# Two gated feed-forward layers around a two-branch convolutional mixer with meta tokens

A Trainium2 kernel in raw Bass, and a series of changes to it. Each change is traced through the code, then its result is given.

The sync engine streams weight blocks through a ring of four `raw` slots; the scalar engine rounds each block to a high part, the vector engine subtracts to get the low part, and the tensor engine forms three products per chunk in PSUM. `raw_loaded`, `hi_ready`, `lo_ready` and `block_used` order that ring, and `emptied` counts what has been read out of PSUM: chunks of `x_tok` at the start, two to a bank, and banks afterwards. At the start the tensor engine transposes `x_tok` two chunks at a time into banks 4 to 6, raising `x_turned` by 2 per pair, and each pair is copied into `res`. The scalar and vector `operand` functions turn `res` into `x_hi` and `x_lo`, counted by `xhi_ready` and `xlo_ready`. In the last phase the token rows lie on partitions, each group of `last_group` accumulates in two banks of its own, and the residual of every group but the last is transposed into the next group's banks, copied to `o_tok` and added; the last group's residual is added in PSUM through the doubled identity.

## The inputs

The reference program's inputs, by name, type and shape:

~~~text
x: float32 [1, 256, 2048]
meta_tokens: float32 [16, 2048]
ffn1_norm: float32 [1, 2048]
ffn1_w_gate: float32 [1, 2048, 5632]
ffn1_w_up: float32 [1, 2048, 5632]
ffn1_w_down: float32 [1, 5632, 2048]
mix_norm: float32 [1, 2048]
w_in: float32 [1, 2048, 5120]
b_in: float32 [1, 5120]
conv_sc_w: float32 [1, 3, 1024]
conv_cf_w: float32 [1, 31, 1024]
conv_cf_b: float32 [1, 1024]
ln_cf_g: float32 [1, 1024]
ln_cf_b: float32 [1, 1024]
w_out: float32 [1, 2048, 2048]
ffn2_norm: float32 [1, 2048]
ffn2_w_gate: float32 [1, 2048, 5632]
ffn2_w_up: float32 [1, 2048, 5632]
ffn2_w_down: float32 [1, 5632, 2048]
final_norm: float32 [2048]
~~~

## The kernel

This version passes the check below. Parts that the changes do not touch are left out, as marked.

~~~python
from contextlib import ExitStack
import concourse.bass as bass
from concourse import mybir
ALU = mybir.AluOpType
ACT = mybir.ActivationFunctionType
F32 = mybir.dt.float32
F32R = mybir.dt.float32r
P = 128
EPS = 1e-6
BLOCK = 1024
RING = 4
BANK = 512
SET = 4
def build(nc, x, meta_tokens, ffn1_norm, ffn1_w_gate, ffn1_w_up, ffn1_w_down, mix_norm, w_in, b_in,
          conv_sc_w, conv_cf_w, conv_cf_b, ln_cf_g, ln_cf_b, w_out,
          ffn2_norm, ffn2_w_gate, ffn2_w_up, ffn2_w_down, final_norm, out):
    D = x.shape[2]
    SEQ = x.shape[1]
    META = meta_tokens.shape[0]
    T = META + SEQ
    FF = ffn1_w_gate.shape[2]
    KD = D // P
    KF = FF // P
    DS = conv_sc_w.shape[2]
    KS = DS // P
    SCW = conv_sc_w.shape[1]
    CFW = conv_cf_w.shape[1]
    PAD = CFW - 1 - META
    HALVES = SEQ // P
    ALL = slice(0, T)
    KEPT = slice(META, T)
    G_FF = KF // 2
    G_D = KD // SET
    G_MIX = KS // 2
    G_B = KS // SET
    N_GU = 2 * KD // 4
    N_DOWN = KF // 2
    N_B = KD // 2
    N_OUT = KS // 2
# ... lines 40 to 50 left out
    with ExitStack() as ctx:
        def sb(name, shape, dt=F32):
            return ctx.enter_context(nc.sbuf_tensor(name, shape, dt))
        def sem(name):
            return ctx.enter_context(nc.semaphore(name))
        ps = ctx.enter_context(nc.psum_tensor("ps", [P, 2 * SET, BANK], F32))
        ROW_BLOCK, BUFFER = T, 4 * T
# ... lines 58 to 81 left out
        x_sums, meta_sum = tok[:, 0:3, :].rearrange("p s h -> p h s"), tok[:, 3, 0:1]
        def at(name, offset, shape, dt=F32):
            return nc.alloc_sbuf_tensor_at(name, shape, dt, offset=offset)
        sum_hi = at("sum_hi", sq_at, [P, T], F32R)
# ... lines 86 to 89 left out
        x2_lo = at("x2_lo", x_at + 0 + 4 * KD * SEQ, [P, KD, SEQ], F32R)
        def weights(name, rows, pitch, shift):
            n = BLOCK // rows
            lead = shift(0) % 32 // 4
# ... lines 94 to 98 left out
        NEAR = SEQ + -(-(SCW - 1) // 4) * 4
# ... lines 100 to 113 left out
        def block_weights(phase, g, i):
            s = slot(phase, g, i)
            if phase in ("gu1", "ag"):
                both = w_rows if isinstance(g, int) and g == 0 else w_class[i // 2]
            elif phase == "down1":
                a, b = down_rows[i]
                both = w_same[a % 4] if b == a + 4 else w_next[a % 4]
            elif phase == "b":
                both = w_kept[b_rows[i][0] % 4]
            else:
                both = w_class[0] if phase in ("cv", "gu2") else w_same[0]
            return both[0][s], both[1][s]
        def raw_rows(phase, s):
            return raw[s][:, :].rearrange("p (c n) -> p c n", c=4 if phase in ("gu1", "ag", "cv", "gu2") else 2)
        o_tok = at("o_tok", x_at, [P, HALVES, D])
        gain_tok = at("gain_tok", x_at + 4 * HALVES * D, [P, D])
        sq_tok = at("sq_tok", x_at + 4 * (HALVES + 1) * D, [P, HALVES, BANK])
        a1_hi = at("a_hi", a_at, [P, KF, T], F32R)
        a1_lo = at("a_lo", a_at + 4 * KF * T, [P, KF, T], F32R)
        a2_both = at("a2_both", a_at + 64, [P, 2, KF, SEQ], F32R)
        a_of = {"gu1": (a1_hi, a1_lo),
                "gu2": (a2_both[:, 0, :, :], a2_both[:, 1, :, :])}
        x_tok = at("x_tok", a_at, [P, HALVES, D])
        m_rows = at("m_rows", a_at + 4 * HALVES * D, [P, HALVES, P])
        par_rows = at("par_rows", a_at + 4 * (HALVES + 1) * D, [P, 4, P])
        gain_rows = at("gain_rows", a_at + 4 * (HALVES + 1) * D + 16 * P, [KD, P])
        tile_bytes = 4 * SEQ
        mix_at = a_at + 0
        y_both = at("y_both", mix_at, [P, 2, 2 * KS, SEQ], F32R)
        y_hi, y_lo = y_both[:, 0, :, :], y_both[:, 1, :, :]
        y_f = at("y_f", mix_at + 4 * KS * tile_bytes, [P, KS, SEQ])
        cs = at("cs", mix_at + 5 * KS * tile_bytes, [P, KS, SEQ])
# ... lines 146 to 152 left out
        PRODUCTS = 6
# ... lines 154 to 164 left out
        def param(name, i):
            if name == "ffn1":
                return gain1[:, i:i + 1]
            return par[:, 0, row0[name] + i:row0[name] + i + 1]
        def bias_in(i):
            return par[:, 1, i:i + 1]
        def cf_tap(k, c):
            row = k * KS + c
            return par[:, 2 + row // P, row % P:row % P + 1]
# ... lines 174 to 202 left out
        last_var_sum, last_var = sem("last_var_sum"), sem("last_var")
        last_sd = sem("last_sd")
        last_newton = [sem(f"last_newton{h}") for h in range(HALVES)]
        ysc_ready, ysc_hi, ysc_lo = sem("ysc_ready"), sem("ysc_hi"), sem("ysc_lo")
        ln_mean_done, ln_mu_set, centred = sem("ln_mean_done"), sem("ln_mu_set"), sem("centred")
        ln_sq, ln_var_sum, ln_var_done = sem("ln_sq"), sem("ln_var_sum"), sem("ln_var_done")
        ln_folded, gain_halved = sem("ln_folded"), sem("gain_halved")
        ln_var, ln_sd, ln_newton, normed = sem("ln_var"), sem("ln_sd"), sem("ln_newton"), sem("normed")
        ycf_ready, ycf_hi, ycf_lo = sem("ycf_ready"), sem("ycf_hi"), sem("ycf_lo")
        o_scaled, o_scaled_s, stored = sem("o_scaled"), sem("o_scaled_s"), sem("stored")
        sums_begun = sem("sums_begun")
        ident_doubled = sem("ident_doubled")
        res_turned, res_copied, res_added = sem("res_turned"), sem("res_copied"), sem("res_added")
        def before_block(phase, g, i):
            return block0[phase] + i + n_blocks[phase] * g
        def slot(phase, g, i):
            return (n_blocks[phase] * g + i) % RING if isinstance(g, int) else i % RING
        def turn(phase, g, i):
            if isinstance(g, int):
                return (block0[phase] + n_blocks[phase] * g + i) // RING
            return (block0[phase] + i) // RING + n_blocks[phase] // RING * g
        def banks_before(phase, g):
            return KD + SET * group0[phase] + SET * g
        def previous(phase, g):
            if not isinstance(g, int) or g > 0:
                return phase, g - 1
            return (before[phase], n_groups[before[phase]] - 1) if phase in before else ("", 0)
# ... lines 230 to 254 left out
        def tokens(phase):
            return slice(T - width[phase], T)
        STEPS = CFW - 1
# ... lines 258 to 266 left out
        def steps_after(phase, b):
            if phase not in spread or b >= len(spread[phase]):
                return []
            q = first_step[phase] + sum(spread[phase][:b])
            return [(*divmod(i, STEPS), i) for i in range(q, min(q + spread[phase][b], STEPS * KS // 2))]
        out_pieces = [slice(g * BANK, (g + 1) * BANK) for g in range(G_D)]
        wide_pieces = [slice(g * 2 * BANK, (g + 1) * 2 * BANK) for g in range(G_D // 2)]
        HALF_BLOCK = slice(0, 2), slice(2, 4)
        block = ctx.enter_context(nc.Block())
        @block.sync
        def _(sp):
            def load_meta():
                for h in range(HALVES):
                    meta_half = meta_tokens[:, h * (D // 2):(h + 1) * (D // 2)]
                    sp.dma_start(m_rows[:, h, :],
                                 meta_half.rearrange("t (c p) -> c t p", p=P)).then_inc(meta_loaded, 16)
            def load_x(i):
                cols = slice(i * (D // 4), (i + 1) * (D // 4))
                sp.dma_start(x_tok[:, :, cols],
                             x[0, :, cols].rearrange("(h p) d -> p h d", p=P)).then_inc(x_loaded[i], 16)
            def load_first(src):
                dst = raw[0][:, :].rearrange("p (c n) -> p c n", c=4)
                for half in range(2):
                    sp.dma_start(dst[:, 2 * half:2 * half + 2, :],
                                 src[:, 2 * half:2 * half + 2, :]).then_inc(first_loaded[half], 16)
                    if half == 0:
                        load_meta()
            def load(phase, g, i, src, n):
                ahead, s = before_block(phase, g, i), slot(phase, g, i)
                if not isinstance(ahead, int) or ahead >= RING:
                    sp.wait_ge(lo_ready, ahead - (RING - 1))
                sp.dma_start(raw[s][:, :].rearrange("p (c n) -> p c n", n=n), src).then_inc(raw_loaded[s], 16)
            def paired(phase, wa, wb, col_a, col_b):
                rows = [w.rearrange("(q c p) n -> q p c n", c=4, p=P) for w in (wa, wb)]
                every_fourth = [w.rearrange("(c q p) n -> q p c n", q=4, p=P) for w in (wa, wb)]
                def body(g, parity):
                    for i in range(n_blocks[phase]):
                        if phase == "gu1" and isinstance(g, int) and g == 0:
                            for q in {0: (0,), 2: (1,), 4: (2, 3)}.get(i, ()):
                                load_x(q)
                        apart = phase in ("gu1", "ag") and not (isinstance(g, int) and g == 0)
                        src = (every_fourth if apart else rows)[i % 2][
                            i // 2, :, :, bass.ds(g * 256 + (col_a, col_b)[i % 2], 256)]
                        if phase == "gu1" and isinstance(g, int) and g == 0 and i == 0:
                            load_first(src)
                        else:
                            load(phase, g, i, src, 256)
                over_groups(sp, phase, body)
            def single(phase, w, first_row):
                rows = w.rearrange("(k c p) n -> k p c n", c=2, p=P)
                def body(g, parity):
                    for i in range(n_blocks[phase]):
                        load(phase, g, i, rows[first_row // (2 * P) + i, :, :, bass.ds(g * 512, 512)], 512)
                        if phase == "down2" and g == 0 and i == RING:
                            sp.wait_ge(block_used, block0["down2"])
                            sp.dma_start(gain_tok[:, :], final_norm.unsqueeze(0).broadcast_to([P, D])
                                         ).then_inc(gain_spread, 16)
# ... lines 324 to 341 left out
            for i, cols in enumerate((out_pieces[0], out_pieces[-1])):
                sp.wait_ge(o_scaled, SET + i + 1)
                sp.dma_start(out[0, P:2 * P, cols], o_tok[:, 1, cols]).then_inc(stored, 16)
            sp.wait_ge(stored, 16 * 6)
        @block.gpsimd
        def _(pool):
            pool.memset(ident[:, :], 0.0).then_inc(ident_zero, 1)
            pool.wait_ge(ident_zero, 1)
            pool.affine_select(out=ident[:, :], in_=ident[:, :], compare_op=ALU.not_equal, fill=1.0, base=0,
                               pattern=[[-1, P]], channel_multiplier=1).then_inc(ident_set, 1)
            pool.wait_ge(x_loaded[1], 16)
            for name, src, n in rows0:
                pool.dma_start(par_rows[row0[name]:row0[name] + n, 0, :],
                               src.rearrange("(r p) -> r p", p=P)).then_inc(par_loaded, 16)
            pool.dma_start(par_rows[row0["sc_w"]:n_rows[0], 0, :],
                           conv_sc_w[0].rearrange("k (c p) -> (k c) p", p=P)).then_inc(par_loaded, 16)
            pool.dma_start(par_rows[0:n_rows[1], 1, :],
                           b_in[0].rearrange("(r p) -> r p", p=P)).then_inc(par_loaded, 16)
            taps = conv_cf_w[0].rearrange("k (c p) -> (k c) p", p=P)
            pool.dma_start(par_rows[0:P, 2, :], taps[0:P, :]).then_inc(par_loaded, 16)
            pool.dma_start(par_rows[0:n_rows[3], 3, :], taps[P:P + n_rows[3], :]).then_inc(par_loaded, 16)
            pool.wait_ge(res_turned, HALVES * (G_D - 1))
            pool.affine_select(out=ident[:, :], in_=ident[:, :], compare_op=ALU.not_equal, fill=2.0, base=0,
                               pattern=[[-1, P]], channel_multiplier=1).then_inc(ident_doubled, 1)
        @block.tensor
        def _(pe):
            def turn_pair(q):
                if q % 2 == 0:
                    pe.wait_ge(x_loaded[q // 2], 16)
                if q >= 3:
                    pe.wait_ge(emptied, 2 * (q - 2))
                for c in (2 * q, 2 * q + 1):
                    for h in range(HALVES):
                        at_col = c % 2 * SEQ + h * P
                        m = pe.transpose(ps[:, 4 + q % 3, at_col:at_col + P], x_tok[:, h, c * P:(c + 1) * P],
                                         ident[:, :])
                m.then_inc(x_turned, 2)
            def start_between(i):
                if i in (0, 1, 3):
                    for q in {0: (2, 3), 1: (4, 5), 3: (6, 7)}[i]:
                        turn_pair(q)
                if i == 5:
                    pe.wait_ge(par_loaded, 16 * (len(rows0) + 4))
                    pe.wait_ge(emptied, KD)
                    for s in range(4):
                        pe.transpose(ps[:, 4, s * P:s * P + n_rows[s]], par_rows[0:n_rows[s], s, :],
                                     ident[0:n_rows[s], 0:n_rows[s]]).then_inc(par_turned, 1)
            pe.wait_ge(ones_set, 1)
            def keep_warm(n):
                for _ in range(n):
                    pe.matmul(ps[:, 0, 0:P], ones[:, :], ones[:, :], start=True, stop=True)
            keep_warm(7)
            pe.wait_ge(ident_set, 1)
            pe.wait_ge(gain_loaded, 16)
            pe.transpose(ps[:, 3, 0:KD], gain_rows[:, :], ident[0:KD, 0:KD]).then_inc(gain_turned, 1)
            keep_warm(3)
            turn_pair(0)
            pe.wait_ge(meta_loaded, 16 * HALVES)
            for h in range(HALVES):
                m = pe.transpose(ps[:, 7, h * P:(h + 1) * P], m_rows[:, h, :], ident[:, :])
            m.then_inc(meta_turned, 1)
            turn_pair(1)
            keep_warm(4)
            def product(bank, n, w_high, w_low, act_high, act_low, first, last):
                dst = ps[:, bank, 0:n]
                pe.matmul(dst, w_high, act_high, start=first, stop=False)
                pe.matmul(dst, w_high, act_low, start=False, stop=False)
                return pe.matmul(dst, w_low, act_high, start=False, stop=last)
            def start_group(phase, g):
                if phase != "gu1" or not isinstance(g, int) or g > 0:
                    pe.wait_ge(emptied, banks_before(phase, g) - SET)
            def start_block(phase, g, i):
                pe.wait_ge(lo_ready, before_block(phase, g, i) + 1)
            def sum_over_partitions(dst, toks):
                pe.matmul(dst, ones_r[:, :], sum_hi[:, toks], start=True, stop=False)
                return pe.matmul(dst, ones_r[:, :], sum_lo[:, toks], start=False, stop=True)
            def square_sums(norm, phase):
                pe.wait_ge(sum_low, nth_sum[norm])
                sum_over_partitions(ps[:, 7, 0:width[phase]], tokens(phase)).then_inc(stats_done[norm], 1)
                pe.wait_ge(stats_done[norm], 1)
            def paired(phase, norm):
                toks = tokens(phase)
                def body(g, parity):
                    first_group = isinstance(g, int) and g == 0
                    start_group(phase, g)
                    if norm and isinstance(g, int) and g == 1:
                        pe.wait_ge(var_ready[norm], 1)
                        if norm == "start":
                            pe.wait_ge(par_ready, 4)
                    for i in range(n_blocks[phase]):
                        s = slot(phase, g, i)
                        opening = norm == "start" and first_group
                        if opening and i == 0:
                            pe.wait_ge(first_lo, 1)
                        else:
                            start_block(phase, g, i)
                        w_hi, w_lo = block_weights(phase, g, i)
                        for j, c in ([(j, c) for j in range(2) for c in range(4)] if phase in ("cv", "gu2")
                                     else [(j, c) for c in range(4) for j in range(2)]):
                                k = i // 2 + 4 * c if phase in ("gu1", "ag") and not first_group else 4 * (i // 2) + c
                                if norm and first_group and i % 2 == 0 and j == 0:
                                    pe.wait_ge(xlo_ready[norm], k + 1)
                                if opening and i == 0 and c == 2 and j == 0:
                                    start_block(phase, g, i)
                                cols = slice(j * P, (j + 1) * P)
                                bank = SET * parity + 2 * (i % 2) + j
                                moving = ((x2_hi[:, k, :], x2_lo[:, k, :]) if phase == "gu2"
                                          else (x_hi[:, k, toks], x_lo[:, k, toks]))
                                m = product(bank, width[phase], w_hi[:, c, cols], w_lo[:, c, cols],
                                            *moving, k == 0, k == KD - 1)
                        m.then_inc(block_used, 1)
                        if norm and first_group and i == (6 if norm == "start" else 3):
                            square_sums(norm, phase)
                        if norm == "start" and first_group:
                            start_between(i)
                over_groups(pe, phase, body)
            def pairs_group(phase, g, row_pairs, high, low):
                toks = tokens(phase)
                start_group(phase, g)
                for i, rows in enumerate(row_pairs):
# ... lines 462 to 465 left out
                    for c, k in enumerate(rows):
                        for j in range(SET):
                            cols = slice(j * P, (j + 1) * P)
                            m = product(SET * (g % 2) + j, width[phase], w_hi[:, c, cols], w_lo[:, c, cols],
                                        high[:, k, toks], low[:, k, toks], i == 0 and c == 0,
                                        i == len(row_pairs) - 1 and c == 1)
                    m.then_inc(block_used, 1)
            def single_group(phase, g, parity, high, low, first_k, toks, n_k, ready, per_block, extra=None):
                start_group(phase, g)
                for i in range(n_blocks[phase]):
# ... lines 476 to 480 left out
                    for j in range(SET):
                        for c in range(2):
                            k = 2 * i + c
                            cols = slice(j * P, (j + 1) * P)
                            m = product(SET * parity + j, width[phase], w_hi[:, c, cols], w_lo[:, c, cols],
                                        high[:, first_k + k, toks], low[:, first_k + k, toks],
                                        k == 0, k == n_k - 1)
                    m.then_inc(block_used, 1)
                    if extra:
                        extra(n_blocks[phase] * g + i)
            def last_group(g):
                if g == 0:
                    pe.wait_ge(emptied, banks_before("gu2", G_FF - 1))
                else:
                    pe.wait_ge(res_copied, HALVES * g)
                def half_block(i, h):
                        s = slot("down2", g, i)
                        toks = slice(h * P, (h + 1) * P)
                        dst = ps[:, HALVES * g + h, :]
                        for c in range(2):
                            k = 2 * i + c
                            w_high, w_low = (w[:, c, :] for w in block_weights("down2", g, i))
                            a_hi, a_lo = a_of["gu2"]
                            pe.matmul(dst, a_hi[:, k, toks], w_high, start=k == 0, stop=False)
                            pe.matmul(dst, a_lo[:, k, toks], w_high, start=False, stop=False)
                            m = pe.matmul(dst, a_hi[:, k, toks], w_low, start=False, stop=k == KF - 1)
                        return m
                split = N_DOWN - RING if g == G_D - 1 else N_DOWN
                for i in range(split):
                    start_block("down2", g, i)
                    if g == 0:
                        pe.wait_ge(alo_ready["gu2"], i + 1)
                    for h in range(HALVES):
                        m = half_block(i, h)
                    m.then_inc(block_used, 1)
                    if i == N_DOWN // 2 and g < G_D - 1:
                        if g == 0:
                            pe.wait_ge(emptied, banks_before("down2", 0))
                        for h in range(HALVES):
                            for j in range(SET):
                                m = pe.transpose(ps[:, HALVES * (g + 1) + h, j * P:(j + 1) * P],
                                                 res[:, SET * g + j, META + h * P:META + (h + 1) * P], ident[:, :])
                            m.then_inc(res_turned, 1)
                    if i == N_DOWN // 2 and g == G_D - 1:
                        pe.wait_ge(ident_doubled, 1)
                        for h in range(HALVES):
                            for j in range(SET):
                                pe.matmul(ps[:, HALVES * g + h, j * P:(j + 1) * P],
                                          res[:, SET * g + j, META + h * P:META + (h + 1) * P], ident[:, :],
                                          start=False, stop=False)
                if split < N_DOWN:
                    for h in range(HALVES):
                        for i in range(split, N_DOWN):
                            if h == 0:
                                start_block("down2", g, i)
                            m = half_block(i, h)
                        m.then_inc(tile_done, 1)
            def layernorm_sums(b):
                if b == 6:
                    pe.wait_ge(sum_low, nth_sum["ln_mean"])
                    pe.wait_ge(emptied, banks_before("out_sc", 1))
                    sum_over_partitions(ps[:, 0, SEQ:2 * SEQ], slice(0, SEQ)).then_inc(ln_mean_done, 1)
                    pe.wait_ge(ln_mean_done, 1)
                if b == 10:
                    pe.wait_ge(sum_low, nth_sum["ln_var"])
                    pe.wait_ge(emptied, banks_before("out_sc", 2))
                    sum_over_partitions(ps[:, SET, SEQ:2 * SEQ], slice(0, SEQ)).then_inc(ln_var_done, 1)
                    pe.wait_ge(ln_var_done, 1)
                if b == 7:
# ... lines 550 to 557 left out
            for g in range(G_B):
                pairs_group("b", g, b_rows, x_hi, x_lo)
            pe.wait_ge(block_used, block0["out_sc"])
            for g in range(G_D):
                single_group("out_sc", g, g % 2, y_hi, y_lo, 0, slice(0, SEQ), KS,
                             ysc_lo, lambda i: i + 1, layernorm_sums)
            for g in range(G_D):
                single_group("out_cf", g, g % 2, y_hi, y_lo, KS, slice(0, SEQ), KS,
                             ycf_lo, lambda i: i // 2 + 1)
            paired("gu2", "out_cf")
            for g in range(G_D):
                last_group(g)
        @block.scalar
        def _(act):
            act.dma_start(gain_rows[0:KD, :], ffn1_norm[0].rearrange("(r p) -> r p", p=P)).then_inc(gain_loaded, 16)
            def high(phase, g, i):
                s = slot(phase, g, i)
                act.wait_ge(raw_loaded[s], 16 * turn(phase, g, i) + (16 if s else 0))
                ahead = before_block(phase, g, i)
                if not isinstance(ahead, int) or ahead >= RING:
                    act.wait_ge(block_used, ahead - (RING - 1))
                act.activation(block_weights(phase, g, i)[0], raw_rows(phase, s), ACT.Copy).then_inc(hi_ready, 1)
            def operand(phase, norm, t):
                toks = tokens(phase)
                act.wait_ge(emptied, 2 * (t // 2) + 2 if norm == "start" else banks_before(norm, 0) + t + 1)
                dst = x2_hi[:, t, :] if phase == "gu2" else x_hi[:, t, toks]
                act.activation(dst, res[:, t, toks], ACT.Copy,
                               scale=param(gain_of[norm], t)).then_inc(xhi_ready[norm], 1)
            def square(phase, norm, t):
                toks = tokens(phase)
                if t >= 2:
                    act.wait_ge(sum_ready[norm], t - 1)
                act.activation(sq[:, t % 2, toks], res[:, t, toks], ACT.Square).then_inc(sq_ready[norm], 1)
            def token_squares(g, h):
                if g < G_D - 1:
                    act.wait_ge(res_added, HALVES * g + h + 1)
                    act.activation(sq_tok[:, h, :], o_tok[:, h, out_pieces[g]], ACT.Square,
                                   accum_out=tok_sums[:, h, g:g + 1]).then_inc(sums_set, 1)
# ... lines 596 to 598 left out
            def residual(b):
                g, i = divmod(b, N_DOWN)
                if i == N_DOWN // 2 + RING and g < G_D - 1:
                    for h in range(HALVES):
                        act.wait_ge(res_turned, HALVES * g + h + 1)
                        act.activation(o_tok[:, h, out_pieces[g]], ps[:, HALVES * (g + 1) + h, :],
                                       ACT.Copy).then_inc(res_copied, 1)
            def root(norm, phase):
                act.wait_ge(var_ready[norm], 1)
                act.activation(step[:, 1, tokens(phase)], step[:, 0, tokens(phase)],
                               ACT.Sqrt).then_inc(sd_ready[norm], 1)
            def finish(now, phase, g, at_step):
                read = banks_before(phase, g) if phase else 0
                if phase in ("gu1", "gu2"):
                    w = width[phase]
                    if at_step == 0:
                        act.wait_ge(emptied, read + 2)
                        act.activation(t1[:, :, 0:w], t1[:, :, 0:w], ACT.Silu).then_inc(silu_ready[phase], 1)
                    if at_step == 1:
                        act.wait_ge(prod_ready[phase], g + 1)
                        act.activation(a_of[phase][0][:, bass.ds(2 * g, 2), 0:w], t2[:, :, 0:w],
                                       ACT.Copy).then_inc(ahi_ready[phase], 1)
                if phase == "down1" and at_step < 2:
                    for j in (0, 1) if at_step == 0 else (2, 3):
# ... lines 623 to 631 left out
                if phase == "ag" and at_step == 0:
                    act.wait_ge(emptied, read + 4)
                    for j in range(2):
                        act.activation(t2[:, j, :], t2[:, j, :], ACT.Sigmoid,
                                       bias=bias_in(4 * KS + 2 * g + j)).then_inc(sig_ready, 1)
                if phase == "cv" and at_step == 0:
                    act.wait_ge(emptied, read + 2)
                    for j in range(2):
                        act.activation(t1[:, j, 0:NEAR], t1[:, j, 0:NEAR], ACT.Identity,
# ... lines 641 to 652 left out
                if phase == "b" and at_step == 0:
                    for c in range(SET * g, SET * (g + 1), 2):
                        act.wait_ge(ysc_ready, c + 2)
                        act.activation(y_hi[:, c:c + 2, :], y_f[:, c:c + 2, :], ACT.Copy).then_inc(ysc_hi, 1)
            def conv_products(phase, b):
                for pair, n, q in steps_after(phase, b):
# ... lines 659 to 666 left out
                    if n < STEPS - 1:
                        if q >= PRODUCTS:
                            act.wait_ge(cf_step, q - PRODUCTS + 1)
                        for c in tiles:
                            act.activation(tap_product[:, q % PRODUCTS, c % 2, :], z[:, c, 2 + n:2 + n + SEQ],
                                           ACT.Copy, scale=cf_tap(2 + n, c)).then_inc(cf_product, 1)
            def layernorm(b):
                if b == 10:
# ... lines 675 to 680 left out
                if b in (16, 18):
# ... lines 682 to 684 left out
                    for c in range(half.start, half.stop):
                        act.activation(y_f[:, c, :], zc[:, c, :], ACT.Silu, scale=param("ln_g", c),
                                       bias=param("ln_b", c)).then_inc(ycf_ready, 1)
                    act.wait_ge(ycf_ready, half.stop)
                    act.activation(y_hi[:, KS + half.start:KS + half.stop, :], y_f[:, half, :],
                                   ACT.Copy).then_inc(ycf_hi, 1)
            def square_x(h, half):
                act.wait_ge(x_loaded[2 * half + 1], 16)
                act.activation(t12[:, :, :].rearrange("p a t -> p (a t)")[:, 0:D // 2],
                               x_tok[:, h, half * (D // 2):(half + 1) * (D // 2)], ACT.Square,
                               accum_out=x_sums[:, h, half:half + 1]).then_inc(x_squared, 1)
            act.wait_ge(gain_turned, 1)
            act.activation(gain1[:, :], ps[:, 3, 0:KD], ACT.Copy).then_inc(gain_ready, 1)
            act.wait_ge(gain_ready, 1)
            act.wait_ge(first_loaded[0], 16)
            act.activation(w_rows[0][0][:, HALF_BLOCK[0], :], raw_rows("gu1", 0)[:, HALF_BLOCK[0], :],
                           ACT.Copy).then_inc(first_hi, 1)
            act.wait_ge(meta_ready, 1)
            for t in (0, 1):
                operand("gu1", "start", t)
            act.wait_ge(first_loaded[1], 16)
            act.activation(w_rows[0][0][:, HALF_BLOCK[1], :], raw_rows("gu1", 0)[:, HALF_BLOCK[1], :],
                           ACT.Copy).then_inc(hi_ready, 1)
            for t in (2, 3):
                operand("gu1", "start", t)
            high("gu1", 0, 1)
            for q in range(1, 4):
                high("gu1", 0, 2 * q)
                for t in range(4 * q, 4 * q + 4):
                    operand("gu1", "start", t)
# ... lines 715 to 732 left out
            for s in range(4):
                act.activation(par[:, s, 0:n_rows[s]], ps[:, 4, s * P:s * P + n_rows[s]],
                               ACT.Copy).then_inc(par_ready, 1)
            act.wait_ge(par_ready, 4)
            def phase_blocks(phase, norm=None, between=None):
                def body(g, parity):
                    for i in range(n_blocks[phase]):
                        if not (phase == "gu1" and isinstance(g, int) and g == 0):
                            high(phase, g, i)
                        if i in (3, 4, 5):
                            finish(phase, *previous(phase, g), i - 3)
                        if norm and isinstance(g, int) and g == 1 and i == 1:
                            root(norm, phase)
                        if phase in spread:
                            conv_products(phase, n_blocks[phase] * g + i)
                        if between:
                            between(n_blocks[phase] * g + i)
# ... lines 750 to 769 left out
            for i, cols in enumerate(out_pieces[1:3]):
                act.wait_ge(o_scaled_s, i + 1)
                act.dma_start(out[0, P:2 * P, cols], o_tok[:, 1, cols]).then_inc(stored, 16)
        @block.vector
        def _(dve):
            dve.memset(ones[:, :], 1.0).then_inc(ones_set, 1)
            def low(phase, g, i):
                s = slot(phase, g, i)
                dve.wait_ge(hi_ready, before_block(phase, g, i) + 1)
                w_hi, w_lo = block_weights(phase, g, i)
                dve.tensor_tensor(w_lo, raw_rows(phase, s), w_hi.bitcast(F32),
                                  ALU.subtract).then_inc(lo_ready, 1)
            def operand(phase, norm, t):
                toks = tokens(phase)
                dve.wait_ge(xhi_ready[norm], t + 1)
                high, low_part = ((x2_hi[:, t, :], x2_lo[:, t, :]) if phase == "gu2"
                                  else (x_hi[:, t, toks], x_lo[:, t, toks]))
                dve.scalar_tensor_tensor(low_part, res[:, t, toks], param(gain_of[norm], t),
                                         high.bitcast(F32), ALU.mult,
                                         ALU.subtract).then_inc(xlo_ready[norm], 1)
            def split_sum(total, toks, n):
                dve.tensor_copy(sum_hi[:, toks], total).then_inc(sum_high, 1)
# ... lines 792 to 806 left out
            def inverse(sd, y, sd_done, steps):
                dve.wait_ge(sd_done, 1)
                dve.reciprocal(y, sd).then_inc(steps, 1)
            def inverse_root(dst, var, sd, y, q, sd_done, steps):
                inverse(sd, y, sd_done, steps)
                newton_step(dst, var, y, q, steps)
# ... lines 813 to 822 left out
            def over_two(row, w, n=2):
                return row.unsqueeze(1).broadcast_to([P, n, w])
            def finish(phase, g, at_step):
# ... lines 826 to 874 left out
                if phase == "b" and at_step == 0:
                    dve.wait_ge(block_used, ended)
                    for c in range(SET * g, SET * (g + 1), 2):
                        half = bank + c % SET
                        dve.tensor_tensor(y_f[:, c:c + 2, :], ps[:, half:half + 2, 0:SEQ],
                                          over_two(rstd[:, toks], SEQ), ALU.mult).then_inc(emptied, 2)
                        dve.wait_ge(emptied, read + c % SET + 2)
                        for t in (c, c + 1):
                            dve.scalar_tensor_tensor(y_f[:, t, :], y_f[:, t, :], bias_in(t), cs[:, t, :],
# ... lines 884 to 888 left out
                if phase in ("down1", "out_sc", "out_cf"):
                    if at_step == 0:
                        dve.wait_ge(block_used, ended)
                        for j in range(SET):
                            t = SET * g + j
                            dve.scalar_tensor_tensor(res[:, t, toks], ps[:, bank + j, 0:w],
                                                     0.5 if phase == "down1" else 1.0, res[:, t, toks],
                                                     ALU.mult, ALU.add).then_inc(emptied, 1)
                    if phase == "out_cf" and at_step == 1:
                        for j in range(SET):
# ... lines 899 to 904 left out
                if phase == "down2" and at_step == 0:
                    dve.wait_ge(block_used, ended)
                    for h in range(HALVES):
                        piece = o_tok[:, h, out_pieces[g]]
                        dve.wait_ge(res_copied, HALVES * g + h + 1)
                        dve.scalar_tensor_tensor(piece, ps[:, HALVES * g + h, :], 0.5, piece, ALU.mult,
                                                 ALU.add).then_inc(res_added, 1)
                if phase == "down2" and at_step == 2:
                    for h in range(HALVES):
# ... lines 914 to 984 left out
            def norm_half(n):
                half = slice(SET * n, SET * (n + 1))
                dve.tensor_tensor(zc[:, half, :], zc[:, half, :], over_two(ln_rstd[:, :], SEQ, SET),
                                  ALU.mult).then_inc(normed, 1)
            def low_y(n):
                half = slice(SET * n, SET * (n + 1))
                dve.wait_ge(ycf_hi, n + 1)
                dve.tensor_tensor(y_lo[:, KS + half.start:KS + half.stop, :], y_f[:, half, :],
                                  y_hi[:, KS + half.start:KS + half.stop, :].bitcast(F32),
                                  ALU.subtract).then_inc(ycf_lo, 1)
            def copy_pair(q):
                dve.wait_ge(x_turned, 2 * q + 2)
                dve.tensor_copy(res[:, 2 * q:2 * q + 2, META:T],
                                ps[:, 4 + q % 3, :].rearrange("p (c t) -> p c t", c=2)).then_inc(emptied, 2)
            copy_pair(0)
            dve.wait_ge(meta_turned, 1)
            dve.tensor_copy(res[:, :, 0:META],
                            ps[:, 7, 0:HALVES * P].rearrange("p (c t) -> p c t", t=META)).then_inc(meta_ready, 1)
            copy_pair(1)
            dve.wait_ge(first_hi, 1)
            dve.tensor_tensor(w_rows[1][0][:, HALF_BLOCK[0], :], raw_rows("gu1", 0)[:, HALF_BLOCK[0], :],
                              w_rows[0][0][:, HALF_BLOCK[0], :].bitcast(F32), ALU.subtract).then_inc(first_lo, 1)
            for t in (0, 1):
                operand("gu1", "start", t)
            dve.wait_ge(hi_ready, 1)
            dve.tensor_tensor(w_rows[1][0][:, HALF_BLOCK[1], :], raw_rows("gu1", 0)[:, HALF_BLOCK[1], :],
                              w_rows[0][0][:, HALF_BLOCK[1], :].bitcast(F32), ALU.subtract).then_inc(lo_ready, 1)
            for t in (2, 3):
                operand("gu1", "start", t)
            low("gu1", 0, 1)
            for q in range(1, 4):
# ... lines 1016 to 1036 left out
            parity_of = [0]
            def phase_blocks(phase, norm=None, between=None, first=None):
                def body(g, parity):
                    parity_of[0] = 1 - parity
                    for i in range(n_blocks[phase]):
                        if not (phase == "gu1" and isinstance(g, int) and g == 0):
                            low(phase, g, i)
                        if first:
                            first(n_blocks[phase] * g + i)
                        at_step = i - 3 if phase == "out_sc" and g == G_D - 1 else i - 2
                        if at_step in (0, 1, 2):
                            finish(*previous(phase, g), at_step)
                        if norm and isinstance(g, int) and g == 0 and i == 7:
                            toks = tokens(phase)
                            dve.wait_ge(stats_done[norm], 1)
                            dve.tensor_scalar(step[:, 0, toks], ps[:, 7, 0:width[phase]], 1.0 / D, EPS,
                                              ALU.mult, ALU.add).then_inc(var_ready[norm], 1)
                        if norm and isinstance(g, int) and g == 1 and i == 1:
                            toks = tokens(phase)
                            inverse_root(rstd[:, toks], step[:, 0, toks], step[:, 1, toks], sq[:, 0, toks],
                                         sq[:, 1, toks], sd_ready[norm], newton[norm])
                        if between:
                            between(n_blocks[phase] * g + i)
                return body
            def run(phase, norm=None, between=None, first=None):
                over_all_but_two(dve, phase, phase_blocks(phase, norm, between, first))
            run("gu1", "start")
            run("down1")
            def ag_between(b):
                if b == 4:
                    dve.memset(z[:, :, 0:PAD], 0.0).then_inc(pad_set, 1)
                conv_adds("ag", b)
            def out_between(b):
                conv_adds("out_sc", b)
                layernorm(b)
# ... lines 1072 to 1108 left out
_INS = ["x", "meta_tokens", "ffn1_norm", "ffn1_w_gate", "ffn1_w_up", "ffn1_w_down", "mix_norm", "w_in",
        "b_in", "conv_sc_w", "conv_cf_w", "conv_cf_b", "ln_cf_g", "ln_cf_b", "w_out",
        "ffn2_norm", "ffn2_w_gate", "ffn2_w_up", "ffn2_w_down", "final_norm"]
def kernel(**inputs):
# ... lines 1113 to 1117 left out
    for name in _INS:
        a = np.ascontiguousarray(inputs[name])
        arrays[f"in_{name}"] = a
        args.append(nc.dram_tensor(f"in_{name}", a.shape, mybir.dt.from_np(a.dtype), kind="ExternalInput").ap())
    out = nc.dram_tensor("out_y", inputs["x"].shape, F32, kind="ExternalOutput").ap()
# ... lines 1123 to 1125 left out
~~~

## The check

Each version is built for the chip and then run in the instruction-level simulator with its race detector on. The run must end, and the outputs must be finite and agree with the reference within bounds. A version can fail by a data race (a PSUM bank conflict among them), a semaphore race, a deadlock, NaN or inf, wrong values, a read of memory that it has not written, or a refusal by the build. The simulator fills memory that was never written with NaN and refuses most reads of bytes that still belong to an earlier tile.

## Change 1, to the kernel above

This one passes the check and is taken as given; a later change starts from it.

~~~diff
--- before.py
+++ after.py
@@ -130,6 +130,7 @@
         sq_tok = at("sq_tok", x_at + 4 * (HALVES + 1) * D, [P, HALVES, BANK])
         a1_hi = at("a_hi", a_at, [P, KF, T], F32R)
         a1_lo = at("a_lo", a_at + 4 * KF * T, [P, KF, T], F32R)
+        a2_line = at("a2_line", a_at + 64, [P, 2 * KF * SEQ], F32R)
         a2_both = at("a2_both", a_at + 64, [P, 2, KF, SEQ], F32R)
         a_of = {"gu1": (a1_hi, a1_lo),
                 "gu2": (a2_both[:, 0, :, :], a2_both[:, 1, :, :])}
@@ -212,6 +213,7 @@
         o_scaled, o_scaled_s, stored = sem("o_scaled"), sem("o_scaled_s"), sem("stored")
         sums_begun = sem("sums_begun")
         ident_doubled = sem("ident_doubled")
+        idle_done = sem("idle_done")
         res_turned, res_copied, res_added = sem("res_turned"), sem("res_copied"), sem("res_added")
         def before_block(phase, g, i):
             return block0[phase] + i + n_blocks[phase] * g
@@ -396,11 +398,11 @@
             pe.transpose(ps[:, 3, 0:KD], gain_rows[:, :], ident[0:KD, 0:KD]).then_inc(gain_turned, 1)
             keep_warm(3)
             turn_pair(0)
+            turn_pair(1)
             pe.wait_ge(meta_loaded, 16 * HALVES)
             for h in range(HALVES):
                 m = pe.transpose(ps[:, 7, h * P:(h + 1) * P], m_rows[:, h, :], ident[:, :])
             m.then_inc(meta_turned, 1)
-            turn_pair(1)
             keep_warm(4)
             def product(bank, n, w_high, w_low, act_high, act_low, first, last):
                 dst = ps[:, bank, 0:n]
@@ -567,6 +569,13 @@
             paired("gu2", "out_cf")
             for g in range(G_D):
                 last_group(g)
+            pe.wait_ge(res_added, HALVES)
+            for n, (columns, first, times) in enumerate(((272, 48, 9), (272, 0, 9), (512, 48, 5), (128, 48, 8), (272, 32, 9))):
+                for _ in range(times):
+                    m = pe.matmul(ps[:, 0, 0:columns], bass.AP(a2_both, 16384, [[2 * KF * SEQ, P], [1, P]]),
+                                  bass.AP(a2_both, first, [[2 * KF * SEQ, P], [1, columns]]), start=True, stop=True)
+                m.then_inc(idle_done, 1)
+                pe.wait_ge(idle_done, n + 1)
         @block.scalar
         def _(act):
             act.dma_start(gain_rows[0:KD, :], ffn1_norm[0].rearrange("(r p) -> r p", p=P)).then_inc(gain_loaded, 16)
@@ -699,6 +708,10 @@
             act.wait_ge(first_loaded[0], 16)
             act.activation(w_rows[0][0][:, HALF_BLOCK[0], :], raw_rows("gu1", 0)[:, HALF_BLOCK[0], :],
                            ACT.Copy).then_inc(first_hi, 1)
+            act.wait_ge(emptied, 2)
+            act.wait_ge(x_turned, 4)
+            act.activation(res[:, 2:4, META:T], ps[:, 5, :].rearrange("p (c t) -> p c t", c=2),
+                           ACT.Copy).then_inc(emptied, 2)
             act.wait_ge(meta_ready, 1)
             for t in (0, 1):
                 operand("gu1", "start", t)
@@ -1000,7 +1013,6 @@
             dve.wait_ge(meta_turned, 1)
             dve.tensor_copy(res[:, :, 0:META],
                             ps[:, 7, 0:HALVES * P].rearrange("p (c t) -> p c t", t=META)).then_inc(meta_ready, 1)
-            copy_pair(1)
             dve.wait_ge(first_hi, 1)
             dve.tensor_tensor(w_rows[1][0][:, HALF_BLOCK[0], :], raw_rows("gu1", 0)[:, HALF_BLOCK[0], :],
                               w_rows[0][0][:, HALF_BLOCK[0], :].bitcast(F32), ALU.subtract).then_inc(first_lo, 1)
~~~

## Change 2, to the kernel above

~~~diff
--- before.py
+++ after.py
@@ -419,6 +419,22 @@
                 pe.wait_ge(sum_low, nth_sum[norm])
                 sum_over_partitions(ps[:, 7, 0:width[phase]], tokens(phase)).then_inc(stats_done[norm], 1)
                 pe.wait_ge(stats_done[norm], 1)
+            def first_block(w_hi, w_lo):
+                for half, rows in enumerate(((0, 1), (2, 3))):
+                    pe.wait_ge((first_hi, hi_ready)[half], 1)
+                    for c in rows:
+                        pe.wait_ge(xhi_ready["start"], c + 1)
+                        for j in range(2):
+                            pe.matmul(ps[:, j, 0:T], w_hi[:, c, j * P:(j + 1) * P], x_hi[:, c, :],
+                                      start=c == 0, stop=False)
+                    pe.wait_ge((first_lo, lo_ready)[half], 1)
+                    for c in rows:
+                        pe.wait_ge(xlo_ready["start"], c + 1)
+                        for j in range(2):
+                            cols = slice(j * P, (j + 1) * P)
+                            pe.matmul(ps[:, j, 0:T], w_hi[:, c, cols], x_lo[:, c, :], start=False, stop=False)
+                            m = pe.matmul(ps[:, j, 0:T], w_lo[:, c, cols], x_hi[:, c, :], start=False, stop=False)
+                return m
             def paired(phase, norm):
                 toks = tokens(phase)
                 def body(g, parity):
@@ -431,11 +447,13 @@
                     for i in range(n_blocks[phase]):
                         s = slot(phase, g, i)
                         opening = norm == "start" and first_group
-                        if opening and i == 0:
-                            pe.wait_ge(first_lo, 1)
-                        else:
+                        if not opening or i > 0:
                             start_block(phase, g, i)
                         w_hi, w_lo = block_weights(phase, g, i)
+                        if opening and i == 0:
+                            first_block(w_hi, w_lo).then_inc(block_used, 1)
+                            start_between(i)
+                            continue
                         for j, c in ([(j, c) for j in range(2) for c in range(4)] if phase in ("cv", "gu2")
                                      else [(j, c) for c in range(4) for j in range(2)]):
                                 k = i // 2 + 4 * c if phase in ("gu1", "ag") and not first_group else 4 * (i // 2) + c
~~~

It adds `first_block`, which issues the opening block's matmuls by half, high-by-high products before those with a low part, behind separate waits. Two things are to be checked: whether every matmul's operands are covered by the waits on `first_hi`, `hi_ready`, `first_lo`, `lo_ready`, `xhi_ready` and `xlo_ready`, and whether banks 0 and 1 each receive all twelve products after one `start`, with `block_used` raised once.

The scalar engine writes chunks 0 and 1 of `w_rows[0][0]` and raises `first_hi`; chunks 2 and 3 make `hi_ready` 1. The vector engine writes the low halves in the same order, raising `first_lo` and then `lo_ready` to 1. `first_block` takes `(first_hi, hi_ready)[half]` before the high products and `(first_lo, lo_ready)[half]` before the others. For chunk `c` it waits for `xhi_ready["start"]` and later `xlo_ready["start"]` at `c + 1`, and the operands are produced in chunk order. Every operand is covered, and none of these producers waits for this block: pairs 0 and 1 were transposed earlier.

Per bank there are four chunks with three matmuls each, twelve in all. Only the high product with `c == 0` has `start`, and it is the first of the twelve into its bank, so the other eleven accumulate. Blocks 2, 4 and 6 continue with `k` 4 to 15, where `k == 0` is false. The returned `m` is the last matmul; it alone raises `block_used`, and matmuls complete in order according to the Trainium skill's TensorE page.

Verdict: it passes the check.

Result: the version passed the check.

## Change 3, on top of change 1

~~~diff
--- before.py
+++ after.py
@@ -130,7 +130,6 @@
         sq_tok = at("sq_tok", x_at + 4 * (HALVES + 1) * D, [P, HALVES, BANK])
         a1_hi = at("a_hi", a_at, [P, KF, T], F32R)
         a1_lo = at("a_lo", a_at + 4 * KF * T, [P, KF, T], F32R)
-        a2_line = at("a2_line", a_at + 64, [P, 2 * KF * SEQ], F32R)
         a2_both = at("a2_both", a_at + 64, [P, 2, KF, SEQ], F32R)
         a_of = {"gu1": (a1_hi, a1_lo),
                 "gu2": (a2_both[:, 0, :, :], a2_both[:, 1, :, :])}
@@ -398,7 +397,6 @@
             pe.transpose(ps[:, 3, 0:KD], gain_rows[:, :], ident[0:KD, 0:KD]).then_inc(gain_turned, 1)
             keep_warm(3)
             turn_pair(0)
-            turn_pair(1)
             pe.wait_ge(meta_loaded, 16 * HALVES)
             for h in range(HALVES):
                 m = pe.transpose(ps[:, 7, h * P:(h + 1) * P], m_rows[:, h, :], ident[:, :])
~~~

It removes the `a2_line` handle and the tensor engine's `turn_pair(1)` call, leaving the scalar engine's copy of bank 5 into `res[:, 2:4, META:T]` in place. Two things are to be checked: whether `x_turned` can reach 4 without work that itself depends on that copy, and whether bank 5 holds the transposes of `x_tok` chunks 2 and 3 when the copy reads it.

`turn_pair(0)` raises `x_turned` by 2. With the other early call gone, the next increment belongs to `turn_pair(2)` in `start_between(0)`, which runs after the opening block's matmuls. The first of those matmuls stands behind `pe.wait_ge(xlo_ready[norm], k + 1)` with `k` 0.

The vector engine raises `xlo_ready` to 1 in `operand("gu1", "start", 0)`, after `dve.wait_ge(xhi_ready[norm], t + 1)`. The scalar engine raises `xhi_ready` to 1 in its own `operand` 0, which stands after `act.wait_ge(x_turned, 4)` in its stream. `first_hi` precedes that wait, so `first_lo` arrives and the tensor engine gets as far as `xlo_ready`. There the circle closes: scalar waits for tensor at 2 of 4, tensor for vector at 0 of 1, vector for scalar at 0 of 1.

Bank 5 is a second fault: chunks 2 and 3 are never transposed, and its first writer is now `turn_pair(4)`. The copy that would read it never issues, so the deadlock comes first.

Verdict: it deadlocks.

Result: the version deadlocked.

~~~text
DeadlockException: Deadlock detected!
simulate(): machine quiescent with 35 timeline(s) still parked — deadlock:
  core 0 I-1086: parked on SemWait { wait: SyncWait { sync_type: semaphore, id: 209, ant_name: Some("res_turned"), wait_mode: sem_ge_imm, wait_value: Some(6), wait_reg: None }, receive_overhead_ns: 8 }
  core 0 I-1117: parked on DeviceAcquire { device: Engine { engine: PE, component: WAIT_STAGE }, role: OTHER, parts: DeviceParts { mask: 65535, mode: 0 } }
  core 0 I-1117: parked on SemWait { wait: SyncWait { sync_type: semaphore, id: 135, ant_name: Some("xlo_ready_start"), wait_mode: sem_ge_imm, wait_value: Some(1), wait_reg: None }, receive_overhead_ns: 29 }
  core 0 I-1118: parked on DeviceAcquire { device: Engine { engine: PE, component: WAIT_STAGE }, role: OTHER, parts: DeviceParts { mask: 65535, mode: 0 } }
[cut]
~~~

## Change 4, to the kernel above

~~~diff
--- before.py
+++ after.py
@@ -441,8 +441,6 @@
                                 k = i // 2 + 4 * c if phase in ("gu1", "ag") and not first_group else 4 * (i // 2) + c
                                 if norm and first_group and i % 2 == 0 and j == 0:
                                     pe.wait_ge(xlo_ready[norm], k + 1)
-                                if opening and i == 0 and c == 2 and j == 0:
-                                    start_block(phase, g, i)
                                 cols = slice(j * P, (j + 1) * P)
                                 bank = SET * parity + 2 * (i % 2) + j
                                 moving = ((x2_hi[:, k, :], x2_lo[:, k, :]) if phase == "gu2"
@@ -491,8 +489,8 @@
             def last_group(g):
                 if g == 0:
                     pe.wait_ge(emptied, banks_before("gu2", G_FF - 1))
-                else:
-                    pe.wait_ge(res_copied, HALVES * g)
+                if g == 2:
+                    pe.wait_ge(emptied, banks_before("down2", 0))
                 def half_block(i, h):
                         s = slot("down2", g, i)
                         toks = slice(h * P, (h + 1) * P)
~~~

It drops the mid-block `start_block` wait in the opening block, and in `last_group` replaces the `res_copied` wait with an `emptied` wait at group 2. Two things are to be checked: whether other waits order the scalar engine's reads of each residual bank before the next group's matmuls overwrite it, and whether `xlo_ready` reaching 3 implies that the second half of the first low weights is written.

During group `g - 1` the transposes fill banks `HALVES * g + h`, and the scalar engine's `residual` copies them out at block `N_DOWN // 2 + RING` of that group. Later in the same stream it issues `high("down2", g, 0)`, which raises `hi_ready`; `low` waits for that and raises `lo_ready`; `start_block("down2", g, 0)` waits for `lo_ready` before group `g` writes. The Trainium skill's PSUM page states that ScalarE's queue is strict FIFO, so the copies are done before that count rises. The new wait at group 2 asks for `banks_before("down2", 0)`, a count group 0 already waited for ahead of its transposes, so it cannot block.

In the opening block `c == 2` with `j == 0` waits for `xlo_ready` 3. The vector engine's stream is `first_lo`, operands 0 and 1, the `HALF_BLOCK[1]` subtraction, then operand 2, which gives the third count. VectorE's queue is strict FIFO as well, so count 3 follows that subtraction. The subtraction itself waited for `hi_ready` 1, which covers the high half.

Verdict: it passes the check.

Result: the version passed the check.

## Change 5, to the kernel above

~~~diff
--- before.py
+++ after.py
@@ -396,6 +396,7 @@
             pe.transpose(ps[:, 3, 0:KD], gain_rows[:, :], ident[0:KD, 0:KD]).then_inc(gain_turned, 1)
             keep_warm(3)
             turn_pair(0)
+            turn_pair(1)
             pe.wait_ge(meta_loaded, 16 * HALVES)
             for h in range(HALVES):
                 m = pe.transpose(ps[:, 7, h * P:(h + 1) * P], m_rows[:, h, :], ident[:, :])
@@ -1000,7 +1001,6 @@
             dve.wait_ge(meta_turned, 1)
             dve.tensor_copy(res[:, :, 0:META],
                             ps[:, 7, 0:HALVES * P].rearrange("p (c t) -> p c t", t=META)).then_inc(meta_ready, 1)
-            copy_pair(1)
             dve.wait_ge(first_hi, 1)
             dve.tensor_tensor(w_rows[1][0][:, HALF_BLOCK[0], :], raw_rows("gu1", 0)[:, HALF_BLOCK[0], :],
                               w_rows[0][0][:, HALF_BLOCK[0], :].bitcast(F32), ALU.subtract).then_inc(first_lo, 1)
~~~

It adds a `turn_pair(1)` call before the meta transposes while keeping the later one, and removes `copy_pair(1)` from the vector engine. Two things are to be checked: whether `res[:, 2:4, META:T]` is still filled and `emptied` still raised for that pair before `operand` waits on it, and whether each later `copy_pair` wait on `x_turned` still means that its own pair has been transposed.

`copy_pair(0)` brings `emptied` to 2. The removed `copy_pair(1)` was what raised it to 4 and filled `res[:, 2:4, META:T]`; no printed line replaces either effect. The scalar engine's operands 0 and 1 need a count of 2 and run. Its operand 2 waits for `2 * (t // 2) + 2`, which is 4.

The vector engine runs operands 0 and 1, takes `hi_ready` 1, writes the second low half, and reaches `operand("gu1", "start", 2)`. That waits for `xhi_ready` 3 while the count is 2, and the third increment is the scalar operand just described. The vector engine's next pair copy stands behind its operands 2 and 3, so `emptied` stays at 2 and neither engine moves. The tensor engine stops at `c == 2`, waiting for `xlo_ready` 3.

The second call also skews the other count: three early calls make `x_turned` 6, so the `2 * q + 2` wait of `copy_pair(2)` would pass before pair 2 is transposed. That copy is never reached, so the deadlock is met first.

Verdict: it deadlocks.

Result: the version deadlocked.

~~~text
DeadlockException: Deadlock detected!
simulate(): machine quiescent with 18 timeline(s) still parked — deadlock:
  core 0 I-1086: parked on SemWait { wait: SyncWait { sync_type: semaphore, id: 208, ant_name: Some("res_turned"), wait_mode: sem_ge_imm, wait_value: Some(6), wait_reg: None }, receive_overhead_ns: 8 }
  core 0 I-11166: parked on SemWait { wait: SyncWait { sync_type: semaphore, id: 132, ant_name: Some("xhi_ready_start"), wait_mode: sem_ge_imm, wait_value: Some(3), wait_reg: None }, receive_overhead_ns: 7 }
  core 0 I-11168: parked on DeviceAcquire { device: Engine { engine: DVE, component: WAIT_STAGE }, role: OTHER, parts: DeviceParts { mask: 65535, mode: 0 } }
  core 0 I-11170: parked on DeviceAcquire { device: Engine { engine: DVE, component: WAIT_STAGE }, role: OTHER, parts: DeviceParts { mask: 65535, mode: 0 } }
[cut]
~~~

## Change 6, to the kernel above

~~~diff
--- before.py
+++ after.py
@@ -400,7 +400,6 @@
             for h in range(HALVES):
                 m = pe.transpose(ps[:, 7, h * P:(h + 1) * P], m_rows[:, h, :], ident[:, :])
             m.then_inc(meta_turned, 1)
-            turn_pair(1)
             keep_warm(4)
             def product(bank, n, w_high, w_low, act_high, act_low, first, last):
                 dst = ps[:, bank, 0:n]
~~~

It removes the tensor engine's `turn_pair(1)` call between the meta transposes and `keep_warm(4)`, leaving the vector engine's `copy_pair(1)` in place. Two things are to be checked: whether `x_turned` can reach 4 without tensor-engine work that itself depends on `copy_pair(1)`, and whether bank 5 holds the transposes of `x_tok` chunks 2 and 3 when `copy_pair(1)` reads it.

`turn_pair(0)` raises `x_turned` to 2. In the vector engine's stream `copy_pair(1)` stands after the meta copy and begins with `dve.wait_ge(x_turned, 2 * q + 2)`, which is 4. The only remaining increments come from the pairs in `start_between`, the first being `turn_pair(2)` after block 0 of `gu1` group 0.

The tensor engine runs the meta transposes and `keep_warm(4)`, then opens block 0 with `pe.wait_ge(first_lo, 1)`. `first_lo` is raised by the vector engine's subtraction on `HALF_BLOCK[0]`, issued after `copy_pair(1)`. So the vector engine waits for 4 with 2 present, and the tensor engine waits for 1 with 0 present before the block that leads to `start_between(0)`. Each holds the other. The scalar engine then stops in operand 2, which needs `emptied` 4 while `copy_pair(0)` alone has given 2.

Bank 5 would be wrong as well: nothing transposes chunks 2 and 3, and its first writer is `turn_pair(4)`. The copy never passes its wait, so the deadlock is met first.

Verdict: it deadlocks.

Result: the version deadlocked.

~~~text
DeadlockException: Deadlock detected!
simulate(): machine quiescent with 15 timeline(s) still parked — deadlock:
  Core 0: DVE waits for PE, PE waits for DVE.
  The program has branches, so an instruction said to be still to come may never run.
  Core 0: DVE is stuck at I-11149 (EventSemaphore, just before kernel.py:996): x_turned (Sem131) is 2 and must be >= 4. PE I-1149 (Matmult, kernel.py:376) would add 2, but comes 29 instructions after I-1116, where PE is stuck; 5 more instructions would add to it.
  Core 0: PE
~~~
